# A change to a kernel

A Trainium2 kernel in raw Bass for eight cores. Each change is traced through the code before it is run; then its result is given, and at the end why.

## The inputs

From the reference program:

~~~python
D_MODEL = 1024
BATCH = 32
SEQ = 2048
DEPTH = 1
MIX_W = D_MODEL
POOL_W = (3 * D_MODEL) // 8
SSM_W = (3 * D_MODEL) // 8
ATT_W = D_MODEL - POOL_W - SSM_W
IN_W = 2 * MIX_W
POOL_WINDOWS = (2, 4, 8, 16)
POOL_GROUPS = len(POOL_WINDOWS)
POOL_GW = POOL_W // POOL_GROUPS
SSM_GROUP = 16
SSM_NG = SSM_W // SSM_GROUP
SSM_N = 64
DT_MIN = 1e-3
DT_MAX = 1e-1
N_MEM = 256
MEM_HEADS = 4
MEM_HD = ATT_W // MEM_HEADS
EPS = 1e-6
def setup_inputs(seed: int = 0) -> dict:
    key = jax.random.key(seed)
    ks = jax.random.split(key, 20)
    f32 = jnp.float32
    nrm = lambda k, shape, s: jax.random.normal(k, shape, f32) * s
    n_idx = jnp.arange(SSM_N, dtype=f32)
    a_re = -0.5 + nrm(ks[5], (DEPTH, SSM_NG, SSM_N), 1e-2)
    a_im = math.pi * n_idx[None, None, :] + nrm(ks[6], (DEPTH, SSM_NG, SSM_N), 1e-2)
    log_dt = jax.random.uniform(ks[7], (DEPTH, SSM_NG), f32, math.log(DT_MIN), math.log(DT_MAX))
    return {
        "x": nrm(ks[0], (BATCH, SEQ, D_MODEL), 1.0),
        "mem": nrm(ks[1], (BATCH, N_MEM, D_MODEL), 1.0),
        "g_pre": 1.0 + nrm(ks[2], (DEPTH, D_MODEL), 0.02),
        "w_in": nrm(ks[3], (DEPTH, D_MODEL, IN_W), D_MODEL ** -0.5),
        "w_pool": nrm(ks[4], (DEPTH, POOL_GROUPS, POOL_GW, POOL_GW), POOL_GW ** -0.5),
        "pool_scale": 1.0 + nrm(ks[8], (DEPTH, POOL_W), 0.02),
        "a_re": a_re,
        "a_im": a_im,
        "log_dt": log_dt,
        "b_re": nrm(ks[9], (DEPTH, SSM_NG, SSM_N, SSM_GROUP), (2 * SSM_GROUP) ** -0.5),
        "b_im": nrm(ks[10], (DEPTH, SSM_NG, SSM_N, SSM_GROUP), (2 * SSM_GROUP) ** -0.5),
        "c_re": nrm(ks[11], (DEPTH, SSM_NG, SSM_GROUP, SSM_N), (2 * SSM_N) ** -0.5),
        "c_im": nrm(ks[12], (DEPTH, SSM_NG, SSM_GROUP, SSM_N), (2 * SSM_N) ** -0.5),
        "d_skip": nrm(ks[13], (DEPTH, SSM_W), 1.0),
        "w_glu": nrm(ks[14], (DEPTH, SSM_W, 2 * SSM_W), SSM_W ** -0.5),
        "g_mem": 1.0 + nrm(ks[15], (DEPTH, D_MODEL), 0.02),
        "w_kv": nrm(ks[16], (DEPTH, D_MODEL, 2 * ATT_W), D_MODEL ** -0.5),
        "w_out": nrm(ks[17], (DEPTH, MIX_W, D_MODEL), MIX_W ** -0.5),
        "g_post": 1.0 + nrm(ks[18], (DEPTH, D_MODEL), 0.02),
    }
~~~

## The kernel

This version passes the check below. Parts that the changes do not touch are left out, as marked.

~~~python
import contextlib
import math
import numpy as np
import concourse.bass as bass
import concourse.mybir as mybir
from concourse.bass_utils import run_bass_kernel_spmd
F32 = mybir.dt.float32
BF16 = mybir.dt.bfloat16
AF = mybir.ActivationFunctionType
ALU = mybir.AluOpType
N_CORES = 8
D = 1024
SSM_W = 384
ATT_W = 256
WINDOWS = (2, 4, 8, 16)
N_MEM = 256
EPS = 1e-6
Q = 8
T = 1024
M = T // Q
GATES = (6, 0, 7, 1, 2, 3, 4, 5)
class Area:
    def __init__(self, base):
        self.base = base
        self.tensor = base.tensor
        self.off0 = base.offset
        self.pstep = base.ap[0][0]
        self.n = base.ap[-1][1]
    def v(self, dims=None, off=0, p0=0, np_=128):
        if dims is None:
            dims = [[1, self.n]]
        return bass.AP(self.tensor, self.off0 + p0 * self.pstep + off,
                       [[self.pstep, np_]] + [list(d) for d in dims])
class Sig:
    def __init__(self, nc, es, name, keys, unit=1):
        self.sem = es.enter_context(nc.semaphore(name))
        self.pos = {k: (i + 1) * unit for i, k in enumerate(keys)}
    def at(self, *key):
        return self.pos[key]
def build_nc(NB, L):
    nc = bass.Bass("TRN2", target_bir_lowering=False)
    NT = L // T
    tiles = [(b, i) for b in range(NB) for i in range(NT)]
    N = len(tiles)
    def din(name, shape):
        return nc.dram_tensor(name, list(shape), F32, kind="ExternalInput").ap()
# ... lines 47 to 64 left out
    out_d = nc.dram_tensor("out", [NB, L, D], F32, kind="ExternalOutput").ap()
    with contextlib.ExitStack() as es:
        def raw(name, n, dt):
            return es.enter_context(nc.sbuf_tensor(name, [128, n], dt))
        def sb(name, n, dt):
            return Area(raw(name, n, dt)[:])
# ... lines 71 to 78 left out
        rQ = sb("rQ", 12, F32)
        gpost = sb("gpost", 1024, F32)
        identb = sb("identb", 128, BF16)
        shift = sb("shift", 240, BF16)
# ... lines 83 to 96 left out
        PT = Area(PT_t[:].bitcast(BF16))
# ... lines 98 to 100 left out
        st_in = sb("st_in", 12, F32)
        st_out = sb("st_out", 8, F32)
        Hc = sb("Hc", 24, F32)
        late = raw("late", 11312, F32)
        lpos = [0]
        def carve(n, dt, reset=False):
            if reset:
                lpos[0] = 0
            w = n if dt == F32 else n // 2
            c0 = lpos[0]
            lpos[0] += w
            assert lpos[0] <= 11312, lpos[0]
            base = late[:, c0:c0 + w]
            return Area(base if dt == F32 else base.bitcast(dt))
        wo = carve(8 * 1024, BF16)
        xr = [carve(1024, F32) for _ in range(2)]
        t1f = carve(1024, F32)
        t1b = Area(t1f.base.bitcast(BF16))
        T1 = carve(2 * 4 * 129, F32)
        T2 = carve(516, F32)
        T3 = carve(516, F32)
        Hs = [carve(2 * 512, BF16) for _ in range(2)]
        SB = carve(1056, F32)
        SS = [Area(SA_t[:]), SB]
# ... lines 125 to 144 left out
        ps = es.enter_context(nc.psum_tensor("ps_all", [128, 4096], F32))
        tr = [Area(ps[:, 512 * k:512 * k + 512].bitcast(BF16)) for k in range(2)]
        pS = Area(ps[:, 0:1024])
        pA = Area(ps[:, 1024:2048])
        pB = Area(ps[:, 2048:3072])
        pX = Area(ps[:, 3072:4096])
        def sig(name, keys, unit=1):
            return Sig(nc, es, name, [k if isinstance(k, tuple) else (k,) for k in keys], unit)
# ... lines 153 to 159 left out
        U = range(4)
# ... lines 161 to 237 left out
        att_g = sig("att_gated", [(n, a) for n in tn for a in range(2)])
        omm = sig("out_matmul", [(n, k) for n in tn for k in range(8)])
        o_sq = sig("out_sq", [(n, k) for n in tn for k in range(8)])
        o_ms = sig("out_ms", [(n, k) for n in tn for k in range(8)])
        o_r = sig("out_rstd", [(n, k) for n in tn for k in range(8)])
        o_n = sig("out_normed", [(n, k) for n in tn for k in range(8)])
        o_add = sig("out_added", [(n, k) for n in tn for k in range(8)])
        xr_ld = [sig(f"xr{k}_ld", [(n, j) for n in tn for j in range(k, 8, 2)], 16) for k in range(2)]
        out_st = [sig(f"out{k}_st", [(n, j) for n in tn for j in range(k, 8, 2)], 16) for k in range(2)]
        def rows(d, n, j):
            b, i = tiles[n]
            return d[b, i * T:(i + 1) * T, :].rearrange("(m j) d -> j m d", j=Q)[j]
        def pool_rows(k):
            return ((0, 96 * k, 96), (96, 288 + 32 * k, 32))
        def sync_program(e):
            def load(buf, src, s, dims=None, off=0, np_=128):
                e.dma_start(out=buf.v(dims, off=off, np_=np_), in_=src).then_inc(s.sem, 16)
            def load_front(front):
                q = fpos[front]
                kind, n, j = front
                if q >= 3:
                    e.wait_ge(fr_h.sem, fr_h.at(*fronts[q - 3]))
                src = rows(x_d, n, j) if kind == "x" else mem_d[n, j * 128:(j + 1) * 128, :]
                e.dma_start(out=xn[q % 3].v(), in_=src).then_inc(x_ld[q % 3].sem, 16)
            def load_residual(n, j):
                s = out_st[j % 2]
                if j >= 2:
                    e.wait_ge(s.sem, s.at(n, j - 2))
                elif n > 0:
                    e.wait_ge(s.sem, s.at(n - 1, 6 + j))
                e.dma_start(out=xr[j % 2].v(), in_=rows(x_d, n, j)).then_inc(xr_ld[j % 2].sem, 16)
            def store(n, j):
                e.wait_ge(o_add.sem, o_add.at(n, j))
                e.dma_start(out=rows(out_d, n, j), in_=xr[j % 2].v()).then_inc(out_st[j % 2].sem, 16)
            for k in ("ldt", "are", "aim"):
                load(sm[k], sm_d[k], sm_ld)
# ... lines 274 to 278 left out
            load(ctab, ctab_d, small_ld)
            load(gpost, gpost_d.partition_broadcast(128), small_ld)
            load(wps, w_pool_d, misc_ld, np_=96)
            load(psc, pscale_d.partition_broadcast(96), misc_ld, np_=96)
# ... lines 283 to 315 left out
        def scalar_program(e):
            def load_w(p):
                hf, dc = divmod(p, 8)
                e.dma_start(out=stage[p % 4].v(), in_=w_in_d[dc * 128:(dc + 1) * 128, hf * 1024:(hf + 1) * 1024]
                            ).then_inc(w_ld[p % 4].sem, 16)
            def cast_w(p):
                hf, dc = divmod(p, 8)
                e.wait_ge(w_ld[p % 4].sem, w_ld[p % 4].at(p // 4))
                m = 640 if hf == 0 else 1024
                e.activation(out=wi.v([[1, m]], off=dc * 2048 + hf * 1024), in_=stage[p % 4].v([[1, m]]), func=AF.Copy,
                             scale=small.v([[1, 1]], off=dc)).then_inc(w_cast.sem, 1)
            def square(front):
# ... lines 328 to 336 left out
                elif q > 10 and fronts[q - 1][2] == 7:
                    e.wait_ge(o_add.sem, o_add.at(fronts[q - 1][1] - 1, 7))
                unused = yaT if q < 10 else t1b
                e.activation(out=unused.v([[1, 1024]]), in_=xn[q % 3].v(), func=AF.Square,
                             accum_out=st_in.v([[1, 1]], off=4 * (q % 3))).then_inc(fr_sq.sem, 1)
            def hT_copy(n, j):
                e.wait_ge(fr_t.sem, fr_t.at("x", n, j))
                e.activation(out=hT.v([[1024, 8], [1, 128]], off=j * 128), in_=tr[j % 2].v([[128, 8], [1, 128]]),
                             func=AF.Copy).then_inc(hT_cp.sem, 1)
            def glu_tanh(n, u):
                e.wait_ge(glu_mm.sem, glu_mm.at(n, u))
                if u > 0:
                    e.wait_ge(glu_m.sem, glu_m.at(n, u - 1))
                else:
                    e.wait_ge(rout.sem, rout.at(n, 2, 7))
                e.activation(out=T2.v([[1, 512]]), in_=pX.v([[1, 512]], off=512), func=AF.Tanh,
                             scale=0.5).then_inc(glu_t.sem, 1)
            def q_copy(n, a):
                e.wait_ge(qmm.sem, qmm.at(n, a))
                if n > 0 and a == 0:
                    e.wait_ge(pool_g.sem, pool_g.at(n - 1, 2))
                e.activation(out=qT.v([[1, 1024]], off=1024 * a), in_=(pB if a else pA).v(),
                             func=AF.Copy).then_inc(q_cp.sem, 1)
            def ug_copy(n, c):
                e.wait_ge(utr.sem, utr.at(n, c))
                if n > 0 and c == 0:
                    e.wait_ge(glu_mm.sem, glu_mm.at(n - 1, 5))
                e.activation(out=Ug[c].v(), in_=tr[c % 2].v(), func=AF.Copy).then_inc(ug_cp.sem, 1)
            def score_exp(n, u, mc):
                e.wait_ge(smm.sem, smm.at(n, u, mc))
                if u > 0 and mc == 0:
                    e.wait_ge(pvmm.sem, pvmm.at(n, u - 1))
                elif u == 0 and mc == 0 and n > 0:
                    e.wait_ge(att_g.sem, att_g.at(n - 1, 1))
                e.activation(out=PT.v([[1, 1024]], off=1024 * mc), in_=pS.v(), func=AF.Exp).then_inc(pexp.sem, 1)
            def den_inverse(n, u):
                e.wait_ge(pvmm.sem, pvmm.at(n, u))
                if u > 0:
                    e.wait_ge(ya.sem, ya.at(n, u - 1, 1))
                e.activation(out=ld.v(np_=64), in_=pX.v([[1, 512]], p0=64, np_=64), func=AF.Ln).then_inc(den.sem, 1)
                e.activation(out=ld.v(p0=64, np_=64), in_=pX.v([[1, 512]], off=512, np_=64),
                             func=AF.Ln).then_inc(den.sem, 1)
                e.wait_ge(den.sem, den.at(n, u, 1))
                e.activation(out=ld.v(), in_=ld.v(), func=AF.Exp, scale=-1.0).then_inc(den.sem, 1)
            def out_square(n, j):
                e.wait_ge(omm.sem, omm.at(n, j))
                if j >= 2:
                    e.wait_ge(o_n.sem, o_n.at(n, j - 2))
                if j > 0:
                    e.wait_ge(o_sq.sem, o_sq.at(n, j - 1))
                e.activation(out=hb[0].v(), in_=(pB if j % 2 else pA).v(), func=AF.Square,
                             accum_out=st_out.v([[1, 1]], off=4 * (j % 2))).then_inc(o_sq.sem, 1)
            def y_gelu(n, c):
                e.wait_ge(ymm.sem, ymm.at(n, c))
                if c == 0:
                    e.wait_ge(utr.sem, utr.at(n, 2))
                e.activation(out=Um.v([[16, 8], [384, 8], [1, 16]], off=c * 128),
                             in_=pX.v([[128, 8], [16, 8], [1, 16]]), func=AF.Gelu_apprx_tanh).then_inc(gelu.sem, 1)
            def yg_copy(n, c):
                e.wait_ge(ytr.sem, ytr.at(n, c))
                e.activation(out=Ug[c].v(), in_=tr[(c + 1) % 2].v(), func=AF.Copy).then_inc(yg_cp.sem, 1)
            def decay_rows(n, c):
                if c > 0:
                    e.wait_ge(rout.sem, rout.at(n, c - 1, 7))
                elif n > 0:
                    e.wait_ge(ssm_g.sem, ssm_g.at(n - 1, 5))
                e.activation(out=T3.v([[129, 4], [1, 128]], off=1), in_=rQ.v([[1, 4], [0, 128]], off=4 * c),
                             func=AF.Copy).then_inc(decay.sem, 1)
            def pool_copy(n, k):
                e.wait_ge(pmm.sem, pmm.at(n, k))
                if k == 0:
                    e.wait_ge(halo.sem, halo.at(n))
                e.activation(out=Up.v([[1, 1024]], off=k * 1056 + 32), in_=(pB if k == 1 else pA).v([[1, 128], [128, 8]]),
                             func=AF.Copy).then_inc(pool_cp.sem, 1)
            def gate_silu(n, k):
                c = GATES[k]
                e.wait_ge(gmm.sem, gmm.at(n, k))
                if c == 6:
                    e.wait_ge(pvmm.sem, pvmm.at(n, 3))
                elif c == 7:
                    e.wait_ge(att_g.sem, att_g.at(n, 0))
                out = attg.v() if c >= 6 else Gt.v([[1, 1024]], off=c * 1024)
                e.activation(out=out, in_=(pA if k % 2 else pB).v(), func=AF.Silu).then_inc(gate.sem, 1)
            def kT_copy(b):
                e.wait_ge(kvmm.sem, kvmm.at(b, 0))
                e.activation(out=kT.v(), in_=pX.v([[1, 512]]), func=AF.Copy, scale=0.125).then_inc(kT_cp.sem, 1)
            def square_ahead(n):
                q = fpos["x", n, 7] + 1 if n > 0 else 10
                for k in range(3):
                    square(fronts[q + k])
            for p in range(4):
                load_w(p)
# ... lines 429 to 443 left out
            def fold_copy(dc):
                e.wait_ge(fold_mm.sem, fold_mm.at(dc))
                for gi0, o, off, dims in ((0, 0, 0, [[96, 3], [1, 96]]), (3, 96, 288, [[32, 3], [1, 32]])):
                    e.activation(out=wi.v([[128, 3], [1, dims[1][1]]], off=dc * 2048 + 640 + o),
                                 in_=pX.v(dims, off=512 * (dc % 2) + off), func=AF.Copy,
                                 scale=small.v([[1, 1]], off=dc)).then_inc(fold_cp.sem, 1)
            for dc in range(8):
                cast_w(dc)
                e.wait_ge(foldT.sem, foldT.at(dc))
                if dc >= 2:
                    e.wait_ge(fold_mm.sem, fold_mm.at(dc - 2))
                e.activation(out=wT[dc % 2].v(np_=96), in_=pA.v([[1, 512]], off=512 * (dc % 2), np_=96),
                             func=AF.Copy).then_inc(foldT_cp.sem, 1)
                e.wait_ge(w_cast.sem, w_cast.at(dc))
# ... lines 458 to 577 left out
        def vector_program(e):
            cnt = [0]
            def tt(out, a, b, op, done=None):
                if cnt[0]:
                    e.wait_ge(vset.sem, cnt[0])
                if done is None:
                    e.tensor_tensor(out=out, in0=a, in1=b, op=op).then_inc(vset.sem, 1)
                    cnt[0] += 1
                else:
                    e.tensor_tensor(out=out, in0=a, in1=b, op=op).then_inc(done.sem, 1)
            def ts(out, a, s, op):
                if cnt[0]:
                    e.wait_ge(vset.sem, cnt[0])
                e.tensor_scalar(out=out, in0=a, scalar1=s, scalar2=None, op0=op).then_inc(vset.sem, 1)
                cnt[0] += 1
            def fill(out, val):
                e.memset(out, val).then_inc(vset.sem, 1)
                cnt[0] += 1
            def cp(out, a):
                if cnt[0]:
                    e.wait_ge(vset.sem, cnt[0])
                e.tensor_copy(out=out, in_=a).then_inc(vset.sem, 1)
                cnt[0] += 1
            t1, t2 = sm["t1"], sm["t2"]
            def cmul(outr, outi, ar_, ai_, br_, bi_, m1, m2):
                tt(m1, ar_, br_, ALU.mult)
                tt(m2, ai_, bi_, ALU.mult)
                tt(outr, m1, m2, ALU.subtract)
                tt(m1, ar_, bi_, ALU.mult)
                tt(m2, ai_, br_, ALU.mult)
                tt(outi, m1, m2, ALU.add)
            def csquare(cr, ci_):
                tt(t1.v(), cr.v(), cr.v(), ALU.mult)
                tt(t2.v(), ci_.v(), ci_.v(), ALU.mult)
                tt(ci_.v(), cr.v(), ci_.v(), ALU.mult)
                ts(ci_.v(), ci_.v(), 2.0, ALU.mult)
                tt(cr.v(), t1.v(), t2.v(), ALU.subtract)
            def h_scale(front):
                q = fpos[front]
                e.wait_ge(fr_r.sem, fr_r.at(*front))
                if q >= 2:
                    e.wait_ge(fr_t.sem, fr_t.at(*fronts[q - 2]))
                e.tensor_scalar(out=hb[q % 2].v(), in0=xn[q % 3].v(), scalar1=st_in.v([[1, 1]], off=4 * (q % 3) + 2),
                                scalar2=None, op0=ALU.mult).then_inc(fr_h.sem, 1)
            def u_copy(n, j):
                e.wait_ge(umm.sem, umm.at(n, j))
                e.tensor_copy(out=Um.v([[128, 24], [1, 16]], off=16 * j),
                              in_=pB.v([[16, 24], [1, 16]], off=512 * (j % 2))).then_inc(um_cp.sem, 1)
            def glu_mult(n, u):
                e.wait_ge(glu_t.sem, glu_t.at(n, u))
                if u > 0:
                    e.wait_ge(ssm_g.sem, ssm_g.at(n, u - 1))
                e.scalar_tensor_tensor(out=T3.v([[1, 512]]), in0=T2.v([[1, 512]]), scalar=1.0, in1=pX.v([[1, 512]]),
                                       op0=ALU.add, op1=ALU.mult).then_inc(glu_m.sem, 1)
            def carry_in(n, c):
                dst = T1.v([[516, 2], [129, 4], [1, 1]])
                if c > 0:
                    e.wait_ge(rout.sem, rout.at(n, c - 1, 7))
                elif n > 0:
                    e.wait_ge(rout.sem, rout.at(n - 1, 2, 7))
                    e.wait_ge(ssm_g.sem, ssm_g.at(n - 1, 5))
                else:
                    e.wait_ge(w3_cp.sem, w3_cp.at(1))
                    e.wait_ge(kmm.sem, kmm.at(2))
                e.memset(T3.v([[129, 4], [1, 1]]), 0.0).then_inc(car_in.sem, 1)
                if tiles[n][1] == 0:
                    e.memset(dst, 0.0).then_inc(car_in.sem, 1)
                else:
                    e.tensor_copy(out=dst, in_=Hc.v([[12, 2], [1, 4], [1, 1]], off=4 * c)).then_inc(car_in.sem, 1)
            def rotate_in(n, c):
                d = [[128, 4], [1, 128]]
                g = [[129, 4], [1, 128]]
                xre, xim = pX.v(d), pX.v(d, off=512)
                cs, sn = cosT.v(g, off=516 * c + 1), sinT.v(g, off=516 * c + 1)
                a, re, im = T2.v(d), T1.v(g, off=1), T1.v(g, off=517)
                e.wait_ge(xmm.sem, xmm.at(n, c))
                if c > 0:
                    e.wait_ge(rout.sem, rout.at(n, c - 1, 7))
                e.tensor_tensor(out=re, in0=xim, in1=sn, op=ALU.mult).then_inc(rin.sem, 1)
                e.tensor_tensor(out=a, in0=xre, in1=cs, op=ALU.mult).then_inc(rin.sem, 1)
                e.wait_ge(rin.sem, rin.at(n, c, 1))
                e.tensor_tensor(out=re, in0=a, in1=re, op=ALU.add).then_inc(rin.sem, 1)
                e.tensor_tensor(out=im, in0=xre, in1=sn, op=ALU.mult).then_inc(rin.sem, 1)
                e.wait_ge(rin.sem, rin.at(n, c, 2))
                e.tensor_tensor(out=a, in0=xim, in1=cs, op=ALU.mult).then_inc(rin.sem, 1)
                e.wait_ge(rin.sem, rin.at(n, c, 4))
                e.tensor_tensor(out=im, in0=a, in1=im, op=ALU.subtract).then_inc(rin.sem, 1)
            def scans(n, c):
                e.wait_ge(rin.sem, rin.at(n, c, 5))
                e.wait_ge(car_in.sem, car_in.at(n, c, 1))
                e.wait_ge(decay.sem, decay.at(n, c))
                for part in range(2):
                    g = T1.v([[1, 516]], off=516 * part)
                    e.tensor_tensor_scan(out=g, data0=T3.v(), data1=g, initial=0.0, op0=ALU.mult,
                                         op1=ALU.add).then_inc(scan.sem, 1)
            def rotate_out(n, c):
                gr, gi = T1.v([[1, 516]]), T1.v([[1, 516]], off=516)
                cs, sn = cosT.v([[1, 516]], off=516 * c), sinT.v([[1, 516]], off=516 * c)
                g = [[129, 4], [1, 128]]
                one = [[129, 4], [1, 1]]
                e.wait_ge(scan.sem, scan.at(n, c, 1))
                if c == 2:
                    e.wait_ge(ymm.sem, ymm.at(n, 0))
                for part, (p, q_, op) in enumerate(((cs, sn, ALU.subtract), (sn, cs, ALU.add))):
                    if part == 1:
                        e.wait_ge(rout.sem, rout.at(n, c, 3))
                    e.tensor_tensor(out=T2.v(), in0=gr, in1=p, op=ALU.mult).then_inc(rout.sem, 1)
                    e.tensor_tensor(out=T3.v(), in0=gi, in1=q_, op=ALU.mult).then_inc(rout.sem, 1)
                    e.wait_ge(rout.sem, rout.at(n, c, 4 * part + 1))
                    e.tensor_tensor(out=Hs[c % 2].v([[128, 4], [1, 128]], off=512 * part), in0=T2.v(g), in1=T3.v(g),
                                    op=op).then_inc(rout.sem, 1)
                    e.tensor_tensor(out=Hc.v([[1, 4], [1, 1]], off=12 * part + 4 * c), in0=T2.v(one, off=128),
                                    in1=T3.v(one, off=128), op=op).then_inc(rout.sem, 1)
            def out_norm(n, j):
                e.wait_ge(o_r.sem, o_r.at(n, j))
                if j > 0:
                    e.wait_ge(o_add.sem, o_add.at(n, j - 1))
                elif n > 0:
                    e.wait_ge(o_add.sem, o_add.at(n - 1, 7))
                e.scalar_tensor_tensor(out=t1f.v(), in0=(pB if j % 2 else pA).v(),
                                       scalar=st_out.v([[1, 1]], off=4 * (j % 2) + 2), in1=gpost.v(), op0=ALU.mult,
                                       op1=ALU.mult).then_inc(o_n.sem, 1)
            def att_scale(n, u):
                a, half = divmod(u, 2)
                e.wait_ge(den.sem, den.at(n, u, 2))
                if u == 0 and n > 0:
                    e.wait_ge(att_g.sem, att_g.at(n - 1, 1))
                for hh in range(2):
                    e.tensor_tensor(out=yaT.v([[1, 512]], off=1024 * a + 512 * half, p0=64 * hh, np_=64),
                                    in0=pX.v([[1, 512]], off=512 * hh, p0=64 * hh, np_=64),
                                    in1=ld.v(p0=64 * hh, np_=64), op=ALU.mult).then_inc(ya.sem, 1)
            def window_sum(n, k):
                e.wait_ge(pool_cp.sem, pool_cp.at(n, k))
                if k == 2:
                    e.wait_ge(pool_g.sem, pool_g.at(n, 0))
                elif n > 0:
                    e.wait_ge(pool_g.sem, pool_g.at(n - 1, 2))
                for h, (p0, np_, w) in enumerate(((0, 96, WINDOWS[k]), (96, 32, 16))):
                    e.tensor_tensor_scan(out=SS[k % 2].v([[1, 1040]], p0=p0, np_=np_),
                                         data0=Up.v([[1, 1040]], off=k * 1056 + 16, p0=p0, np_=np_),
                                         data1=Up.v([[1, 1040]], off=k * 1056 + 16 - w, p0=p0, np_=np_), initial=0.0,
                                         op0=ALU.add, op1=ALU.subtract).then_inc(wsum.sem, 1)
                e.wait_ge(wsum.sem, wsum.at(n, k, 1))
                S = SS[k % 2]
                if tiles[n][1] == 0:
                    e.tensor_tensor(out=S.v([[1, 16]], off=16), in0=S.v([[1, 16]], off=16),
                                    in1=ctab.v([[1, 16]], off=16 * k), op=ALU.mult).then_inc(wedge.sem, 1)
                    e.wait_ge(wedge.sem, wedge.at(tiles[n][0], k))
                e.scalar_tensor_tensor(out=S.v([[1, 1024]], off=16), in0=S.v([[1, 1024]], off=16),
                                       scalar=small.v([[1, 1]], off=16 + k), in1=Up.v([[1, 1024]], off=k * 1056 + 32),
                                       op0=ALU.mult, op1=ALU.subtract).then_inc(pdiff.sem, 1)
            def mem_copy(b):
                for j in range(2):
                    e.wait_ge(fr_t.sem, fr_t.at("m", b, j))
                    e.tensor_tensor(out=Um.v([[256, 8], [1, 128]], off=j * 128), in0=tr[j].v([[128, 8], [1, 128]]),
                                    in1=small.v([[1, 8], [0, 128]], off=8), op=ALU.mult).then_inc(memT_cp.sem, 1)
            def V_copy(b):
                e.wait_ge(kvmm.sem, kvmm.at(b, 1))
                for hh in range(2):
                    for mc in range(2):
                        e.tensor_copy(out=Vv.v([[512, 2], [1, 64]], off=(2 * hh + mc) * 128 + 64 * hh),
                                      in_=pX.v([[128, 2], [1, 64]], off=512 + 256 * mc + 64 * hh)).then_inc(V_cp.sem, 1)
            fill(sm["hp"].v([[1, 1]]), math.pi / 2)
            fill(small.v([[1, 1]], off=20), -0.5)
            F = 12
            one_, lam_r, lam_i = [[1, F]], Lr.v([[1, F]], off=F), Li.v([[1, F]], off=F)
# ... lines 744 to 766 left out
            def double_tables(m):
                w = min(m, 129 - m)
                prb, pib = pr.v([[1, 12], [0, w]]), pi_.v([[1, 12], [0, w]])
                c0, s0 = cosT.v([[129, 12], [1, w]]), sinT.v([[129, 12], [1, w]])
                c1, s1 = cosT.v([[129, 12], [1, w]], off=m), sinT.v([[129, 12], [1, w]], off=m)
                cmul(c1, s1, c0, s0, prb, pib, tA.v([[w, 12], [1, w]]), tB.v([[w, 12], [1, w]]))
                if m < 128:
                    csquare(pr, pi_)
            def powers(k):
                cmul(Lr.v(one_, off=k * F), Li.v(one_, off=k * F), Lr.v(one_, off=(k - 1) * F),
                     Li.v(one_, off=(k - 1) * F), lam_r, lam_i, t1.v(), t2.v())
# ... lines 778 to 787 left out
            lm1, dn, cr, ci_ = sm["ai"], sm["dt"], sm["cr"], sm["ci"]
            ts(lm1.v(), lam_r, -1.0, ALU.add)
            tt(t1.v(), sm["are"].v(), sm["are"].v(), ALU.mult)
            tt(t2.v(), sm["aim"].v(), sm["aim"].v(), ALU.mult)
            tt(dn.v(), t1.v(), t2.v(), ALU.add)
            e.wait_ge(vset.sem, cnt[0])
            e.reciprocal(out=dn.v(), in_=dn.v()).then_inc(vset.sem, 1)
            cnt[0] += 1
            tt(t1.v(), lm1.v(), sm["are"].v(), ALU.mult)
            tt(t2.v(), lam_i, sm["aim"].v(), ALU.mult)
            tt(cr.v(), t1.v(), t2.v(), ALU.add)
            tt(cr.v(), cr.v(), dn.v(), ALU.mult)
            tt(t1.v(), lam_i, sm["are"].v(), ALU.mult)
# ... lines 801 to 810 left out
            def w1_tables(half):
                o = 6 * half
                er, ei = Er.v([[1, 6], [12, 8], [0, 16]], off=o), Ei.v([[1, 6], [12, 8], [0, 16]], off=o)
                br = smb["bre"].v([[16, 6], [0, 8], [1, 16]], off=16 * o)
                bi = smb["bim"].v([[16, 6], [0, 8], [1, 16]], off=16 * o)
                d = [[128, 6], [16, 8], [1, 16]]
                cmul(Wr.v(d, off=128 * o), Wi.v(d, off=128 * o), er, ei, br, bi, tA.v(d), tB.v(d))
                e.wait_ge(vset.sem, cnt[0])
                e.nop().then_inc(wr_ready.sem, 1)
# ... lines 820 to 852 left out
            tt(Dg.v(d16, np_=16), identf.v([[0, 24], [1, 16]], np_=16), dsk.v([[1, 24], [0, 16]], np_=16), ALU.mult)
            e.wait_ge(vset.sem, cnt[0])
            for r in range(3):
                e.wait_ge(kmm.sem, kmm.at(r))
                e.tensor_tensor(out=Kb.v([[128, 8], [1, 16]], off=1024 * r, np_=16),
                                in0=pX.v([[128, 8], [1, 16]], np_=16), in1=Dg.v([[16, 8], [1, 16]], off=128 * r, np_=16),
                                op=ALU.add).then_inc(k_cp.sem, 1)
                e.tensor_copy(out=Kb.v([[128, 8], [1, 112]], off=1024 * r + 16, np_=16),
                              in_=pX.v([[128, 8], [1, 112]], off=16, np_=16)).then_inc(k_cp.sem, 1)
            window_sum(0, 0)
            e.wait_ge(k_cp.sem, k_cp.at(5))
            window_sum(0, 1)
            window_sum(0, 2)
            for c in range(3):
                carry_in(0, c)
                rotate_in(0, c)
                scans(0, c)
                rotate_out(0, c)
            for k in range(3):
                e.wait_ge(wo_ld.sem, wo_ld.at(7))
                e.tensor_scalar(out=wo.v([[1, 1024]], off=(3 + k) * 1024), in0=wo.v([[1, 1024]], off=(3 + k) * 1024),
                                scalar1=0.5, scalar2=None, op0=ALU.mult).then_inc(wo_scaled.sem, 1)
            def ahead(n):
                q = fpos["x", n, 7] + 1 if n > 0 else 10
                h_scale(fronts[q])
                h_scale(fronts[q + 1])
            if N > 1:
                ahead(0)
            for n in range(1, N):
                if tiles[n][1] == 0:
                    mem_copy(tiles[n][0])
                    h_scale(("x", n, 0))
                    h_scale(("x", n, 1))
                    V_copy(tiles[n][0])
                for j in range(8):
                    if j + 2 < 8:
                        h_scale(("x", n, j + 2))
                    if j >= 1:
                        u_copy(n, j - 1)
                        if j <= 6:
                            glu_mult(n - 1, j - 1)
                u_copy(n, 7)
                carry_in(n, 0)
                rotate_in(n, 0)
                out_norm(n - 1, 0)
                scans(n, 0)
                out_norm(n - 1, 1)
                att_scale(n, 0)
                rotate_out(n, 0)
                out_norm(n - 1, 2)
                out_norm(n - 1, 3)
                att_scale(n, 1)
                carry_in(n, 1)
                rotate_in(n, 1)
                out_norm(n - 1, 4)
                scans(n, 1)
                out_norm(n - 1, 5)
                att_scale(n, 2)
                rotate_out(n, 1)
                out_norm(n - 1, 6)
                att_scale(n, 3)
                out_norm(n - 1, 7)
                carry_in(n, 2)
                window_sum(n, 0)
                rotate_in(n, 2)
                scans(n, 2)
                window_sum(n, 1)
                rotate_out(n, 2)
                window_sum(n, 2)
                if n + 1 < N:
                    ahead(n)
            for u in range(6):
                glu_mult(N - 1, u)
            for j in range(8):
                out_norm(N - 1, j)
        def gpsimd_program(e):
            def front_rstd(front):
                q = fpos[front]
                o = 4 * (q % 3)
                e.wait_ge(fr_sq.sem, fr_sq.at(*front))
                e.tensor_scalar(out=st_in.v([[1, 1]], off=o + 1), in0=st_in.v([[1, 1]], off=o), scalar1=1.0 / D,
                                scalar2=EPS, op0=ALU.mult, op1=ALU.add).then_inc(fr_ms.sem, 1)
                e.wait_ge(fr_ms.sem, fr_ms.at(*front))
                e.tensor_tensor(out=st_in.v([[1, 1]], off=o + 2), in0=st_in.v([[1, 1]], off=o + 1),
                                in1=small.v([[1, 1]], off=20), op=ALU.pow).then_inc(fr_r.sem, 1)
            def ssm_gate(n, u):
                c, h = divmod(u, 2)
                e.wait_ge(glu_m.sem, glu_m.at(n, u))
                gv = Gt.v([[1, 512]], off=(3 + c) * 1024 + 512 * h)
                e.tensor_tensor(out=gv, in0=T3.v([[1, 512]]), in1=gv, op=ALU.mult).then_inc(ssm_g.sem, 1)
            def out_row(n, j):
                o = 4 * (j % 2)
                e.wait_ge(o_sq.sem, o_sq.at(n, j))
                e.tensor_scalar(out=st_out.v([[1, 1]], off=o + 1), in0=st_out.v([[1, 1]], off=o), scalar1=1.0 / D,
                                scalar2=EPS, op0=ALU.mult, op1=ALU.add).then_inc(o_ms.sem, 1)
                e.wait_ge(o_ms.sem, o_ms.at(n, j))
                e.tensor_tensor(out=st_out.v([[1, 1]], off=o + 2), in0=st_out.v([[1, 1]], off=o + 1),
                                in1=small.v([[1, 1]], off=20), op=ALU.pow).then_inc(o_r.sem, 1)
            def residual(n, j):
                e.wait_ge(o_n.sem, o_n.at(n, j))
                e.wait_ge(xr_ld[j % 2].sem, xr_ld[j % 2].at(n, j))
                e.tensor_tensor(out=xr[j % 2].v(), in0=xr[j % 2].v(), in1=t1f.v(), op=ALU.add).then_inc(o_add.sem, 1)
            def pool_gate(n, k):
                e.wait_ge(pdiff.sem, pdiff.at(n, k))
                e.wait_ge(gate.sem, gate.at(n, GATES.index(k)))
                gv = Gt.v([[128, 8], [1, 128]], off=k * 1024)
                e.tensor_tensor(out=gv, in0=SS[k % 2].v([[1, 8], [8, 128]], off=16), in1=gv,
                                op=ALU.mult).then_inc(pool_g.sem, 1)
            def att_gate(n, a):
                e.wait_ge(gate.sem, gate.at(n, GATES.index(6 + a)))
                e.wait_ge(ya.sem, ya.at(n, 3, 1))
                e.tensor_tensor(out=Gt.v([[1, 1024]], off=(6 + a) * 1024), in0=yaT.v([[1, 1024]], off=1024 * a),
                                in1=attg.v(), op=ALU.mult).then_inc(att_g.sem, 1)
            def halo_move(n):
                e.wait_ge(pdiff.sem, pdiff.at(n, 2))
                if tiles[n + 1][1] == 0:
                    e.memset(Up.v([[1056, 3], [1, 16]], off=16), 0.0).then_inc(halo.sem, 1)
                else:
                    e.tensor_copy(out=Up.v([[1056, 3], [1, 16]], off=16),
                                  in_=Up.v([[1056, 3], [1, 16]], off=1040)).then_inc(halo.sem, 1)
            e.memset(Vv.v(), 1.0).then_inc(Vones.sem, 1)
            e.memset(shift.v(), 0.0).then_inc(shift_set.sem, 1)
            for j in range(3):
                front_rstd(("x", 0, j))
            e.wait_ge(shift_set.sem, 1)
            e.tensor_copy(out=shift.v([[1, 16]], off=112, np_=16), in_=identf.v([[1, 16]], np_=16)).then_inc(
                shift_set.sem, 1)
            for dc in range(8):
                e.dma_start(out=wkv.v([[1, 512]], off=dc * 512), in_=w_kv_d[dc * 128:(dc + 1) * 128, :]).then_inc(
                    wkv_ld.sem, 16)
            for c in range(3):
                e.dma_start(out=wg.v([[1, 768]], off=c * 768), in_=w_glu_d[c * 128:(c + 1) * 128, :]).then_inc(
                    wg_ld.sem, 16)
            for j in range(3, 8):
                front_rstd(("x", 0, j))
            front_rstd(("m", 0, 0))
            front_rstd(("m", 0, 1))
            e.wait_ge(fold_cp.sem, fold_cp.at(15))
            e.memset(Up.v([[1056, 3], [1, 32]]), 0.0).then_inc(halo.sem, 1)
            def ahead(n):
                q = fpos["x", n, 7] + 1 if n > 0 else 10
                for k in range(3):
                    front_rstd(fronts[q + k])
            att_gate(0, 0)
            att_gate(0, 1)
            e.wait_ge(kmm.sem, kmm.at(2))
            e.wait_ge(w3_cp.sem, w3_cp.at(1))
            e.wait_ge(t_cp.sem, t_cp.at(2))
            for c in range(8):
                e.dma_start(out=wo.v([[1, 1024]], off=c * 1024), in_=w_out_d[c * 128:(c + 1) * 128, :]).then_inc(
                    wo_ld.sem, 16)
            for k in range(3):
                pool_gate(0, k)
            if N > 1:
                halo_move(0)
                ahead(0)
            for n in range(1, N):
                if tiles[n][1] == 0:
                    front_rstd(("x", n, 1))
                    front_rstd(("x", n, 2))
                for j in range(8):
                    if j + 3 < 8:
                        front_rstd(("x", n, j + 3))
                    if 1 <= j <= 6:
                        ssm_gate(n - 1, j - 1)
                for j in range(8):
                    out_row(n - 1, j)
                    residual(n - 1, j)
                att_gate(n, 0)
                pool_gate(n, 0)
                att_gate(n, 1)
                pool_gate(n, 1)
                if n + 1 < N:
                    ahead(n)
                pool_gate(n, 2)
                if n + 1 < N:
                    halo_move(n)
            for u in range(6):
                ssm_gate(N - 1, u)
            for j in range(8):
                out_row(N - 1, j)
                residual(N - 1, j)
        def tensor_program(e):
            def transposes(front):
                q = fpos[front]
                kind, n, j = front
                e.wait_ge(fr_h.sem, fr_h.at(*front))
                if kind == "x" and j >= 2:
                    e.wait_ge(hT_cp.sem, hT_cp.at(n, j - 2))
                elif kind == "m":
                    if n == 0:
                        e.wait_ge(ug_cp.sem, ug_cp.at(0, 2))
                    else:
                        e.wait_ge(yg_cp.sem, yg_cp.at(n * NT - 1, 2))
                elif n > 0 and tiles[n][1] == 0:
                    e.wait_ge(memT_cp.sem, memT_cp.at(tiles[n][0], j))
                elif n > 0:
                    e.wait_ge(yg_cp.sem, yg_cp.at(n - 1, 1 + j))
                for dc in range(8):
                    ins = e.transpose(tr[j % 2].v([[1, 128]], off=dc * 128), hb[q % 2].v([[1, 128]], off=dc * 128),
                                      identb.v())
                ins.then_inc(fr_t.sem, 1)
            def u_block(n, j):
                e.wait_ge(hT_cp.sem, hT_cp.at(n, j))
                if j >= 2:
                    e.wait_ge(um_cp.sem, um_cp.at(n, j - 2))
                elif n > 0:
                    e.wait_ge(gate.sem, gate.at(n - 1, 6))
                for dc in range(8):
                    ins = e.matmul(pB.v([[1, 384]], off=512 * (j % 2)), lhsT=hT.v([[1, 128]], off=dc * 1024 + j * 128),
                                   rhs=wi.v([[1, 384]], off=dc * 2048), start=dc == 0, stop=dc == 7)
                ins.then_inc(umm.sem, 1)
            def glu(n, u):
                c, h = divmod(u, 2)
                if u == 0:
                    e.wait_ge(yg_cp.sem, yg_cp.at(n, 2))
                    if n + 1 < N and tiles[n + 1][1] == 0:
                        e.wait_ge(kT_cp.sem, kT_cp.at(tiles[n + 1][0]))
                        e.wait_ge(V_cp.sem, V_cp.at(tiles[n + 1][0], 3))
                else:
                    e.wait_ge(glu_m.sem, glu_m.at(n, u - 1))
                for half, oc in ((0, c), (1, 3 + c)):
                    for ct in range(3):
                        ins = e.matmul(pX.v([[1, 512]], off=512 * half), lhsT=wg.v([[1, 128]], off=ct * 768 + oc * 128),
                                       rhs=Ug[ct].v([[1, 512]], off=512 * h), start=ct == 0, stop=ct == 2)
                ins.then_inc(glu_mm.sem, 1)
            def proj_half(bank, col, h):
                for dc in range(8):
                    ins = e.matmul(bank.v([[1, 512]], off=512 * h), lhsT=wi.v([[1, 128]], off=dc * 2048 + col),
                                   rhs=hT.v([[1, 512]], off=dc * 1024 + 512 * h), start=dc == 0, stop=dc == 7)
                return ins
            def q_chunk(n, a):
                if a == 0:
                    e.wait_ge(hT_cp.sem, hT_cp.at(n, 7))
                    if n > 0:
                        e.wait_ge(gate.sem, gate.at(n - 1, 7))
                else:
                    e.wait_ge(um_cp.sem, um_cp.at(n, 7))
                bank = pA if a == 0 else pB
                proj_half(bank, 384 + 128 * a, 0)
                proj_half(bank, 384 + 128 * a, 1).then_inc(qmm.sem, 1)
            def u_transpose(n, c):
                if c == 0:
                    e.wait_ge(um_cp.sem, um_cp.at(n, 7))
                    e.wait_ge(hT_cp.sem, hT_cp.at(n, 6))
                elif c == 1:
                    e.wait_ge(hT_cp.sem, hT_cp.at(n, 7))
                else:
                    e.wait_ge(ug_cp.sem, ug_cp.at(n, 0))
                for k in range(8):
                    ins = e.transpose(tr[c % 2].v([[1, 128]], off=k * 128),
                                      Um.v([[1, 128]], off=(8 * c + k) * 128), identb.v())
                ins.then_inc(utr.sem, 1)
# ... lines 1106 to 1152 left out
            def y_transpose(n, c):
                e.wait_ge(gelu.sem, gelu.at(n, c))
                if c < 2:
                    e.wait_ge(pexp.sem, pexp.at(n, 3, 1))
                    if n == 0:
                        e.wait_ge(t_cp.sem, t_cp.at(2))
                else:
                    e.wait_ge(yg_cp.sem, yg_cp.at(n, 0))
                for j in range(8):
                    ins = e.transpose(tr[(c + 1) % 2].v([[1, 128]], off=j * 128),
                                      Um.v([[1, 128]], off=j * 384 + c * 128), identb.v())
                ins.then_inc(ytr.sem, 1)
# ... lines 1165 to 1190 left out
                    e.wait_ge(ya.sem, ya.at(n, u - 1, 1))
                for hh in range(2):
                    for mc in range(2):
                        ins = e.matmul(pX.v([[1, 512]], off=512 * hh),
                                       lhsT=Vv.v([[1, 128]], off=((2 * a + hh) * 2 + mc) * 128),
                                       rhs=PT.v([[1, 512]], off=(mc * 2 + hh) * 512), start=mc == 0, stop=mc == 1)
                ins.then_inc(pvmm.sem, 1)
            def pool_chunk(n, k, h):
                if h == 0:
                    if k == 2:
                        e.wait_ge(pool_cp.sem, pool_cp.at(n, 0))
                    elif n > 0:
                        e.wait_ge(o_n.sem, o_n.at(n - 1, 6 + k))
                    else:
                        e.wait_ge(q_cp.sem, q_cp.at(n, k))
                        e.wait_ge(fold_cp.sem, fold_cp.at(15))
                ins = proj_half(pB if k == 1 else pA, 640 + 128 * k, h)
                if h == 1:
                    ins.then_inc(pmm.sem, 1)
            def gate_chunk(n, k):
                if k < 2:
                    e.wait_ge(pool_cp.sem, pool_cp.at(n, 1 + k))
                else:
                    e.wait_ge(gate.sem, gate.at(n, k - 2))
                if n == 0 and k == 0:
                    e.wait_ge(w_cast.sem, w_cast.at(15))
                bank = pB if k % 2 == 0 else pA
                proj_half(bank, 1024 + 128 * GATES[k], 0)
                proj_half(bank, 1024 + 128 * GATES[k], 1).then_inc(gmm.sem, 1)
            def out_half(n, j, h):
                if h == 0:
                    if j == 0:
                        e.wait_ge(ssm_g.sem, ssm_g.at(n, 5))
                        e.wait_ge(pool_g.sem, pool_g.at(n, 2))
                        e.wait_ge(att_g.sem, att_g.at(n, 1))
                        if n + 1 < N:
                            e.wait_ge(q_cp.sem, q_cp.at(n + 1, 0))
                        else:
                            e.wait_ge(gate.sem, gate.at(n, 7))
                    elif j == 1:
                        if n + 1 < N:
                            e.wait_ge(q_cp.sem, q_cp.at(n + 1, 1))
                    else:
                        e.wait_ge(o_n.sem, o_n.at(n, j - 2))
                bank = pA if j % 2 == 0 else pB
                for c in range(8):
                    ins = e.matmul(bank.v([[1, 512]], off=512 * h), lhsT=Gt.v([[1, 128]], off=c * 1024 + j * 128),
                                   rhs=wo.v([[1, 512]], off=c * 1024 + 512 * h), start=c == 0, stop=c == 7)
                if h == 1:
                    ins.then_inc(omm.sem, 1)
            def memory_kv(b):
                for j in range(2):
                    transposes(("m", b, j))
                e.wait_ge(memT_cp.sem, memT_cp.at(b, 1))
                if b == 0:
                    e.wait_ge(wkv_ld.sem, wkv_ld.at(7))
                    e.wait_ge(fold_cp.sem, fold_cp.at(15))
                else:
                    e.wait_ge(gelu.sem, gelu.at(b * NT - 1, 2))
                for a in range(2):
                    for dc in range(8):
                        ins = e.matmul(pX.v([[1, 256]], off=256 * a), lhsT=wkv.v([[1, 128]], off=dc * 512 + a * 128),
                                       rhs=Um.v([[1, 256]], off=dc * 256), start=dc == 0, stop=dc == 7)
                ins.then_inc(kvmm.sem, 1)
                for mc in range(2):
                    for dc in range(8):
                        ins = e.matmul(pX.v([[1, 256]], off=512 + 256 * mc),
                                       lhsT=Um.v([[1, 128]], off=dc * 256 + mc * 128),
                                       rhs=wkv.v([[1, 256]], off=dc * 512 + 256), start=dc == 0, stop=dc == 7)
                ins.then_inc(kvmm.sem, 1)
            def fold():
                e.wait_ge(misc_ld.sem, misc_ld.at(3))
                for dc in range(8):
                    e.wait_ge(w_ld[dc % 4].sem, w_ld[dc % 4].at(dc // 4))
                    if dc >= 2:
                        e.wait_ge(foldT_cp.sem, foldT_cp.at(dc - 2))
                    for gi in range(4):
                        ins = e.transpose(pA.v([[1, 128]], off=512 * (dc % 2) + 128 * gi, np_=96),
                                          stage[dc % 4].v([[1, 96]], off=640 + 96 * gi), identf.v())
                    ins.then_inc(foldT.sem, 1)
                    if dc > 0:
                        fold_matmul(dc - 1)
                fold_matmul(7)
            def fold_matmul(dc):
                e.wait_ge(foldT_cp.sem, foldT_cp.at(dc))
                if dc == 0:
                    e.wait_ge(wps_ready.sem, 1)
                if dc >= 2:
                    e.wait_ge(fold_cp.sem, fold_cp.at(2 * dc - 3))
                for gi in range(4):
                    ins = e.matmul(pX.v([[1, 96]], off=512 * (dc % 2) + 96 * gi),
                                   lhsT=wT[dc % 2].v([[1, 128]], off=128 * gi, np_=96),
                                   rhs=wps.v([[1, 96]], off=96 * gi, np_=96), start=True, stop=True)
                ins.then_inc(fold_mm.sem, 1)
# ... lines 1285 to 1438 left out
            def _(e):
                sync_program(e)
            @block.scalar
            def _(e):
                scalar_program(e)
            @block.vector
            def _(e):
                vector_program(e)
            @block.gpsimd
            def _(e):
                gpsimd_program(e)
            @block.tensor
            def _(e):
                tensor_program(e)
# ... lines 1453 to 1488 left out
_NC_CACHE = {}
def kernel(**inputs):
    x = np.asarray(inputs["x"], dtype=np.float32)
    mem = np.asarray(inputs["mem"], dtype=np.float32)
    B, L, _ = x.shape
    NB = B // N_CORES
# ... lines 1495 to 1508 left out
~~~

## The check

Each version is built for the chip and then run in the instruction-level simulator with its race detector on. The run must end, and the outputs must be finite and agree with the reference within bounds. A version can fail by a data race, a semaphore race, a deadlock, NaN or inf, wrong values, a read of memory that it has not written, or a refusal by the build. The simulator fills memory that was never written with NaN and refuses most reads of bytes that still belong to an earlier tile.

## Change 1, to the kernel above

~~~diff
--- before.py
+++ after.py
@@ -381,7 +381,7 @@
             def out_square(n, j):
                 e.wait_ge(omm.sem, omm.at(n, j))
                 if j >= 2:
-                    e.wait_ge(o_n.sem, o_n.at(n, j - 2))
+                    e.wait_ge(o_add.sem, o_add.at(n, j - 2))
                 if j > 0:
                     e.wait_ge(o_sq.sem, o_sq.at(n, j - 1))
                 e.activation(out=hb[0].v(), in_=(pB if j % 2 else pA).v(), func=AF.Square,
@@ -688,15 +688,20 @@
                                     op=op).then_inc(rout.sem, 1)
                     e.tensor_tensor(out=Hc.v([[1, 4], [1, 1]], off=12 * part + 4 * c), in0=T2.v(one, off=128),
                                     in1=T3.v(one, off=128), op=op).then_inc(rout.sem, 1)
-            def out_norm(n, j):
-                e.wait_ge(o_r.sem, o_r.at(n, j))
+            def out_scale(n, j):
+                e.wait_ge(o_sq.sem, o_sq.at(n, j))
                 if j > 0:
                     e.wait_ge(o_add.sem, o_add.at(n, j - 1))
                 elif n > 0:
                     e.wait_ge(o_add.sem, o_add.at(n - 1, 7))
-                e.scalar_tensor_tensor(out=t1f.v(), in0=(pB if j % 2 else pA).v(),
-                                       scalar=st_out.v([[1, 1]], off=4 * (j % 2) + 2), in1=gpost.v(), op0=ALU.mult,
-                                       op1=ALU.mult).then_inc(o_n.sem, 1)
+                e.tensor_tensor(out=t1f.v(), in0=(pB if j % 2 else pA).v(), in1=gpost.v(),
+                                op=ALU.mult).then_inc(o_n.sem, 1)
+            def out_add(n, j):
+                e.wait_ge(o_r.sem, o_r.at(n, j))
+                e.wait_ge(o_n.sem, o_n.at(n, j))
+                e.wait_ge(xr_ld[j % 2].sem, xr_ld[j % 2].at(n, j))
+                e.scalar_tensor_tensor(out=xr[j % 2].v(), in0=t1f.v(), scalar=st_out.v([[1, 1]], off=4 * (j % 2) + 2),
+                                       in1=xr[j % 2].v(), op0=ALU.mult, op1=ALU.add).then_inc(o_add.sem, 1)
             def att_scale(n, u):
                 a, half = divmod(u, 2)
                 e.wait_ge(den.sem, den.at(n, u, 2))
@@ -894,25 +899,33 @@
                 u_copy(n, 7)
                 carry_in(n, 0)
                 rotate_in(n, 0)
-                out_norm(n - 1, 0)
+                out_scale(n - 1, 0)
                 scans(n, 0)
-                out_norm(n - 1, 1)
+                out_add(n - 1, 0)
+                out_scale(n - 1, 1)
                 att_scale(n, 0)
+                out_add(n - 1, 1)
+                out_scale(n - 1, 2)
                 rotate_out(n, 0)
-                out_norm(n - 1, 2)
-                out_norm(n - 1, 3)
+                out_add(n - 1, 2)
+                out_scale(n - 1, 3)
                 att_scale(n, 1)
+                out_add(n - 1, 3)
                 carry_in(n, 1)
+                out_scale(n - 1, 4)
                 rotate_in(n, 1)
-                out_norm(n - 1, 4)
+                out_add(n - 1, 4)
+                out_scale(n - 1, 5)
                 scans(n, 1)
-                out_norm(n - 1, 5)
+                out_add(n - 1, 5)
                 att_scale(n, 2)
+                out_scale(n - 1, 6)
                 rotate_out(n, 1)
-                out_norm(n - 1, 6)
+                out_add(n - 1, 6)
                 att_scale(n, 3)
-                out_norm(n - 1, 7)
+                out_scale(n - 1, 7)
                 carry_in(n, 2)
+                out_add(n - 1, 7)
                 window_sum(n, 0)
                 rotate_in(n, 2)
                 scans(n, 2)
@@ -924,7 +937,8 @@
             for u in range(6):
                 glu_mult(N - 1, u)
             for j in range(8):
-                out_norm(N - 1, j)
+                out_scale(N - 1, j)
+                out_add(N - 1, j)
         def gpsimd_program(e):
             def front_rstd(front):
                 q = fpos[front]
@@ -948,10 +962,6 @@
                 e.wait_ge(o_ms.sem, o_ms.at(n, j))
                 e.tensor_tensor(out=st_out.v([[1, 1]], off=o + 2), in0=st_out.v([[1, 1]], off=o + 1),
                                 in1=small.v([[1, 1]], off=20), op=ALU.pow).then_inc(o_r.sem, 1)
-            def residual(n, j):
-                e.wait_ge(o_n.sem, o_n.at(n, j))
-                e.wait_ge(xr_ld[j % 2].sem, xr_ld[j % 2].at(n, j))
-                e.tensor_tensor(out=xr[j % 2].v(), in0=xr[j % 2].v(), in1=t1f.v(), op=ALU.add).then_inc(o_add.sem, 1)
             def pool_gate(n, k):
                 e.wait_ge(pdiff.sem, pdiff.at(n, k))
                 e.wait_ge(gate.sem, gate.at(n, GATES.index(k)))
@@ -1017,7 +1027,6 @@
                         ssm_gate(n - 1, j - 1)
                 for j in range(8):
                     out_row(n - 1, j)
-                    residual(n - 1, j)
                 att_gate(n, 0)
                 pool_gate(n, 0)
                 att_gate(n, 1)
@@ -1031,7 +1040,6 @@
                 ssm_gate(N - 1, u)
             for j in range(8):
                 out_row(N - 1, j)
-                residual(N - 1, j)
         def tensor_program(e):
             def transposes(front):
                 q = fpos[front]
~~~

### Trace

1. The hunks, in order.
- `out_square`: for `j >= 2` the wait moves from `o_n.at(n, j - 2)` to `o_add.at(n, j - 2)`. It touches pA/pB, hb[0] and st_out.
- `out_norm` is split on VectorE. `out_scale` waits `o_sq`, multiplies pA/pB by gpost into t1f and increments `o_n`. `out_add` waits `o_r`, `o_n` and `xr_ld`, then writes `xr = t1f * st_out[2] + xr` and increments `o_add`.
- The VectorE main loop gets eight pairs of these calls, some moved across rotate/scan/attention calls.
- The VectorE tail gets eight pairs.
- GpSimd loses `residual`, and its two calls go.

2. Semaphore counts. `o_add` has keys (n, 0..7), unit 1. It was incremented eight times per tile by GpSimd and is now incremented eight times per tile by `out_add`. The loop covers tiles 0..N-2, since iteration n handles n-1, and the tail covers N-1. Every iteration lists j = 0,1,2,3,4,5,6,7 in order for both calls. `o_n` likewise gets eight, all from `out_scale`. Each semaphore has one incrementing engine, and no `residual` remains to double the count.

3. t1f read after write and write after read. VectorE program order is not enough: the Trainium skill's VectorE page states that the drain does not make a same-engine read-after-write safe. `out_add` has `e.wait_ge(o_n.sem, o_n.at(n, j))`, which closes the read. `out_scale(n, j)` waits `o_add.at(n, j - 1)`, or `o_add.at(n - 1, 7)` for j = 0, so t1f is not overwritten while an earlier `out_add` reads it.

4. t1f is also t1b, the scratch of `square`. For the fronts after an x tile's row 7, `square` waits `o_add` of the previous tile's row 7. That event is now VectorE's `out_add(.., 7)`, the last reader of t1f, so the wait still means what is needed. In the other direction, `out_scale(n, 0)` waits `o_sq.at(n, 0)`, raised by ScalarE. That needs omm(n,0), which waits `q_cp(n + 1, 0)`; q needs `hT_cp(n + 1, 7)`, hence all eight squares of tile n+1 have been used. The ScalarE queue is strict FIFO by the PSUM page, so earlier scratch writes precede. No gap remains.

5. Do st_out slots get overwritten early now that `residual` no longer paces GpSimd? Take j = 2, slot 0: `out_row(n, 2)` writes st_out[1] and [2] after `o_sq.at(n, 2)`. `out_square(n, 2)` waits `o_add.at(n, 0)`, raised after `out_add(n, 0)` has read st_out[2]. With the old `o_n` wait this would have been open, because `out_scale` no longer reads the scalar; the first hunk closes it. For j = 7, `o_add.at(n, 5)` does the same. Across tiles, `out_square(n, 0)` follows omm(n,0), which waits `pool_g.at(n, 2)`, then `pdiff(n, 2)`, then VectorE's `window_sum(n, 2)`, placed after `out_add(n - 1, 7)` whose own wait chain is done. Slot 1 follows likewise. `out_add` takes its scalar after `o_r.at(n, j)`, so the pow result is complete.

6. PSUM. `out_scale` now starts on `o_sq`, without GpSimd's two small ops. ScalarE's read of the same bank pair is over at `o_sq.at(n, j)`, so no ScalarE/VectorE collision arises on row j. `out_square(j + 1)` uses the other pair. TensorE's `out_half(j + 2)` waits `o_n.at(n, j)`, raised after VectorE's only read, and `o_n` implies `o_sq`. `pool_chunk` for k = 0, 1 waits `o_n(n - 1, 6)` and `(n - 1, 7)`, also still the last read of pA and pB.

7. xr. `out_add` waits `xr_ld[j % 2].at(n, j)` before reading. `store` waits `o_add.at(n, j)`, and the load of j+2 waits the store's `out_st`. For j = 0 and 1 of the next tile the load waits stores 6 and 7. The in-place write is element on element with equal 1024-wide fp32 patterns. `tensor_tensor` takes one PSUM input, and `scalar_tensor_tensor` takes SBUF operands starting at partition 0, so the two-input quadrant warning is not met. The result is `pA * gpost * rstd + x`, the old value up to rounding.

8. Waits lost with `residual`. GpSimd no longer waits `o_n` and `xr_ld`. `att_gate(n, 0)` then overwrites Gt chunk 6, which `out_half(n - 1, 7)` reads. The last `out_row(n - 1, 7)` waits `o_sq`, which follows omm(n-1,7), so all those matmuls are complete.

9. Deadlock: new cycles? `out_scale(n-1, 2)` now stands before `rotate_out(n, 0)`, and `out_scale(n-1, 6)` before `rotate_out(n, 1)`. They need `out_square` 2 and 6, hence omm 2 and 6. For row 2 a cycle could come from ScalarE's `decay_rows(n, 1)`, which waits `rout(n, 0, 7)`, queued before `out_square(n-1, 2)`, or from a TensorE call waiting on rout before that `out_half`. The ScalarE and TensorE main loops are among the left-out lines, so this stays undecided there.

10. The stronger ScalarE wait. `out_square(2)` needs `o_add(0)`, after `scans(n, 0)`, hence `decay(n, 0)` earlier on ScalarE. `out_square(3)` needs `o_add(1)`, after `att_scale(n, 0)`, hence `den_inverse(n, 0)` earlier. `out_square(5)` needs `den_inverse(n, 1)`. The old code already demanded decay 0 before row 3 and den 0 before row 4, through `o_n(1)` and `o_n(2)`, so each demand moves by one row only. No printed line contradicts the new order.

11. Does the last row add a cycle? `out_add(n-1, 7)` precedes `window_sum(n, 0)`. It needs `out_row(7)` and `xr_ld`. GpSimd's `out_row` calls wait only on ScalarE and on themselves, and the load waits store 5. In the tail, `out_scale(j)` needs omm(j), which needs `o_n(j - 2)`, and `out_square(j)` needs `o_add(j - 2)`; both were raised earlier in the alternation.

12. Weighing. All data accesses close. The riskiest is the st_out[2] read by the later `out_add`, closed by `o_add.at(n, j - 2)` in `out_square`. The residual danger is a deadlock from queue orders in left-out lines, possible but not shown. The forecast is a pass.

Verdict before the run: it passes the check (chance of passing: 73 in 100).

### Result

The version passed the check. It also gave the right result on a Trainium2 chip.

## Why change 1 passed

A near version failed with a data race:

~~~text
PsumBankConflict: PSUM bank conflict (core 0): DVE READ(ps_all) and the earlier Activation READ(ps_all) both use PSUM bank 2, partitions 0-31, and nothing orders them: the earlier instruction is Activation instruction #167 and engine DVE is only synchronized with Activation instructions through #164.
Prior Instruction I-832 : ACT Activation out=[dt.bfloat16@hb0_set:[[1024, 128], [1, 1024]], dt.float32@st_out_set:[[8, 128], [1, 1]]] in=[dt.float32@ps_all_set+1024:[[4096, 128], [1, 1024]], 0, 1, 0] func=ActivationFunctionType.Square  update:S[out_sq]++1
[cut]
~~~

From that version to this one:

~~~diff
--- before.py
+++ after.py
@@ -690,5 +690,5 @@
                                     in1=T3.v(one, off=128), op=op).then_inc(rout.sem, 1)
             def out_scale(n, j):
-                e.wait_ge(omm.sem, omm.at(n, j))
+                e.wait_ge(o_sq.sem, o_sq.at(n, j))
                 if j > 0:
                     e.wait_ge(o_add.sem, o_add.at(n, j - 1))
@@ -1241,5 +1241,4 @@
                     else:
                         e.wait_ge(o_n.sem, o_n.at(n, j - 2))
-                        e.wait_ge(o_sq.sem, o_sq.at(n, j - 2))
                 bank = pA if j % 2 == 0 else pB
                 for c in range(8):
~~~

The easiest place to break is the PSUM read in `out_scale`. It reads `(pB if j % 2 else pA)`, the pair that `out_square` reads on ScalarE. The old `out_norm` was protected by `o_r`: GpSimd raises it only after `out_row` has waited for `o_sq`. The split drops that wait from the PSUM read, and `e.wait_ge(o_sq.sem, o_sq.at(n, j))` takes its place.

The near version waited there on `omm` only. Its message names the ScalarE `Square` reading `ps_all_set+1024`, which is pA and starts in bank 2, against a DVE read of that bank. The DVE instruction is cut, but `out_scale` is the only VectorE reader of pA in the main loop and the tail, and its wait is the only one that the repair adds. The rule comes from the message and the PSUM page, which agree: two engines in one bank and quadrant at once conflict, two reads included.

With the new wait `o_n` implies `o_sq`, so TensorE's removed `o_sq` wait in `out_half` is redundant.

The second exposed place is `st_out`. `out_add` reads the scalar after `o_n`, so the old `o_n` wait in `out_square` would have let row j overwrite the slot of row j - 2. `o_add.at(n, j - 2)` prevents that; a version without it is not run.

The trace in hindsight. The forecast was right. Step 6 decided it: `o_sq` ends ScalarE's read before VectorE's begins, and `o_n` covers both readers for TensorE. Step 12 ranks the `st_out` scalar as riskiest; the near version's failure is the PSUM read that step 6 had closed.

Steps 9 and 10 rested partly on the left-out ScalarE and TensorE loops. Step 9 lists the moves of rows 2 and 6 but omits that `out_scale` of row 4 now precedes `rotate_in(n, 1)` and that of row 5 precedes `scans(n, 1)`. The run ended and the chip gave the right result, which settles the deadlock doubt for the tested inputs.

To carry over. When an operation that reads PSUM is split so that its scalar is needed only later, check that the early half still waits for the other engine's read of the same bank, and that the scalar's slot is guarded by the later half's semaphore.
